# A change to a kernel

A Trainium2 kernel in Tile for eight cores. Each change is traced through the code before it is run; then its result is given, and at the end why.

## The inputs

From the reference program:

~~~python
D_MODEL = 1024
BATCH = 1
SEQ = 256
DEPTH = 2
GRID_W = 64
CTX_LEN = 256
Q_BLOCK = 128
EPS = 1e-6
ROPE_BASE = 10000.0
N_MOD = 6
SC_WIDTH = D_MODEL // 2
SC_IN = 3 * SC_WIDTH
SC_KERNEL = 3
MLA_V = 128
MLA_NOPE = 128
MLA_ROPE = 64
MLA_HEADS = (D_MODEL - SC_WIDTH) // MLA_V
MLA_Q_RANK = 3 * D_MODEL // 8
MLA_KV_RANK = D_MODEL // 4
EVEN_IN = SC_IN + MLA_Q_RANK + MLA_KV_RANK + MLA_ROPE
MLA_SCALE = (MLA_NOPE + MLA_ROPE) ** -0.5
DIFF_WIDTH = 3 * D_MODEL // 4
DIFF_HEAD = 64
DIFF_HEADS = DIFF_WIDTH // (2 * DIFF_HEAD)
DIFF_SCALE = DIFF_HEAD ** -0.5
FNET_WIDTH = D_MODEL - DIFF_WIDTH
FNET_GROUPS = 4
FNET_GROUP_DIM = FNET_WIDTH // FNET_GROUPS
ODD_IN = 3 * DIFF_WIDTH + FNET_WIDTH
D_FF = ((8 * D_MODEL // 3 + 127) // 128) * 128
N_EXPERTS = 8
TOP_K = 2
kernel_name = 'hybrid_diffusion_conv_mla_diffattn_fnet_moe'
_drawn_inputs = setup_float32
def setup_float32(seed: int = 0) -> dict:
    key = jax.random.key(0)
    ks = iter(list(jax.random.split(key, 32)))
    ne, no = (DEPTH + 1) // 2, DEPTH // 2
    D, F, E = D_MODEL, D_FF, N_EXPERTS
    def nrm(shape, std):
        return std * jax.random.normal(next(ks), shape, jnp.float32)
    def gain(shape):
        return 1.0 + nrm(shape, 0.02)
    return {
        'x': nrm((BATCH, SEQ, D), 1.0),
        'c': nrm((BATCH, D), 1.0),
        'ctx': nrm((BATCH, CTX_LEN, D), 1.0),
        'c_ctx': nrm((D,), 1.0),
        'ev_mod_w': nrm((ne, D, N_MOD * D), 0.5 * D ** -0.5),
        'ev_mod_b': nrm((ne, N_MOD * D), 0.02),
        'ev_norm_g': gain((ne, 4, D)),
        'ev_w_in': nrm((ne, D, EVEN_IN), D ** -0.5),
        'ev_conv_w': nrm((ne, SC_KERNEL, SC_WIDTH), SC_KERNEL ** -0.5),
        'ev_q_norm_g': gain((ne, MLA_Q_RANK)),
        'ev_w_uq': nrm((ne, MLA_Q_RANK, MLA_HEADS * (MLA_NOPE + MLA_ROPE)), MLA_Q_RANK ** -0.5),
        'ev_kv_norm_g': gain((ne, MLA_KV_RANK)),
        'ev_w_ukv': nrm((ne, MLA_KV_RANK, MLA_HEADS * (MLA_NOPE + MLA_V)), MLA_KV_RANK ** -0.5),
        'ev_w_out': nrm((ne, D, D), D ** -0.5),
        'ev_ffn_gate': nrm((ne, D, F), D ** -0.5),
        'ev_ffn_up': nrm((ne, D, F), D ** -0.5),
        'ev_ffn_down': nrm((ne, F, D), F ** -0.5),
        'od_mod_w': nrm((no, D, N_MOD * D), 0.5 * D ** -0.5),
        'od_mod_b': nrm((no, N_MOD * D), 0.02),
        'od_norm_g': gain((no, 4, D)),
        'od_w_in': nrm((no, D, ODD_IN), D ** -0.5),
        'od_lambda': nrm((no, 4, DIFF_HEAD), 0.1),
        'od_subln_g': gain((no, 2 * DIFF_HEAD)),
        'od_w_out': nrm((no, D, D), D ** -0.5),
        'od_router': nrm((no, D, E), D ** -0.5),
        'od_exp_gate': nrm((no, E, D, F), D ** -0.5),
        'od_exp_up': nrm((no, E, D, F), D ** -0.5),
        'od_exp_down': nrm((no, E, F, D), F ** -0.5),
    }
def setup_float32(seed=0):
    import zlib
    import numpy as np
    out = dict(_drawn_inputs(seed))
    spreads = {}
    factors = {'ev_q_norm_g': 4.879, 'ev_kv_norm_g': 7.227, 'od_subln_g': 4.159}
    for name, (base, spread) in spreads.items():
        noise = np.random.default_rng([zlib.crc32(name.encode()), seed]).standard_normal(out[name].shape)
        drawn = base * np.exp(spread * noise) if base else spread * noise
        out[name] = __import__('jax').numpy.asarray(drawn.astype(out[name].dtype))
    for name, factor in factors.items():
        out[name] = (out[name] * factor).astype(out[name].dtype)
    return out
def setup_inputs():
    return {k: jnp.asarray(v).astype(jnp.bfloat16) for k, v in setup_float32(0).items()}
~~~

## The kernel

This version passes the check below. Parts that the changes do not touch are left out, as marked.

~~~python
import math
from contextlib import ExitStack
import numpy as np
import ml_dtypes
import concourse.bass as bass
from concourse import mybir
ACT = mybir.ActivationFunctionType
ALU = mybir.AluOpType
AX = mybir.AxisListType
BF = mybir.dt.bfloat16
F32 = mybir.dt.float32
FH = mybir.dt.float16
# ... lines 13 to 17 left out
ds = bass.ds
# ... lines 19 to 30 left out
def _tables():
    t = {}
    p = np.arange(128)
    eye = np.eye(128)
    pair = (p[:, None] % 64 == p[None, :] % 64).astype(float)
    quad = (p[:, None] % 32 == p[None, :] % 32).astype(float)
    onesbd = np.ones((128, 128))
    ltri = (p[:, None] < p[None, :]).astype(float)
    swap = np.zeros((128, 128))
    for i in range(128):
        swap[(i // 64) * 64 + (i + 32) % 64, i] = 1.0
    iota = np.broadcast_to(np.arange(256.0), (128, 256))
    k = np.arange(64)
    ang = 2 * np.pi * np.outer(k, k) / 64
    c64, s64 = np.cos(ang) / 8, np.sin(ang) / 8
    bd = np.zeros((128, 256))
    for g in range(2):
        bd[g * 64:g * 64 + 64, g * 64:g * 64 + 64] = c64
        bd[g * 64:g * 64 + 64, 128 + g * 64:128 + g * 64 + 64] = s64
    sel16 = np.zeros((128, 8, 64))
# ... lines 51 to 59 stand in the diff
    cos, sin = np.cos(a), np.sin(a)
    kp = np.zeros((8, 64, 128))
    for r in range(8):
        kp[r, :32, 0:32] = cos[r * 32:r * 32 + 32]
        kp[r, :32, 32:64] = cos[r * 32:r * 32 + 32]
        kp[r, :32, 64:96] = -sin[r * 32:r * 32 + 32]
        kp[r, :32, 96:128] = sin[r * 32:r * 32 + 32]
        kp[r, 32:, 0:64] = 1.0
    t["kp"] = kp.astype(np.float32)
    cT = np.concatenate([cos.T, cos.T], 0)
    sT = np.concatenate([-sin.T, sin.T], 0)
    qp = np.zeros((2, 64, 2, 128))
# ... lines 72 to 74 left out
    t["qp"] = qp.astype(np.float32)
    t["rd"] = np.concatenate([np.concatenate([cT, cT], 0), np.concatenate([sT, sT], 0)], 1).astype(np.float32)
    kk = np.arange(256)
    ang = 2 * np.pi * np.outer(kk, kk) / 256
    cc, ss = np.cos(ang) / 16, -np.sin(ang) / 16
    dft = np.zeros((8, 128, 2, 2, 32))
    for r in range(8):
        for i in range(2):
            dft[r, :, i, 0] = cc[i * 128:i * 128 + 128, r * 32:r * 32 + 32]
            dft[r, :, i, 1] = ss[i * 128:i * 128 + 128, r * 32:r * 32 + 32]
    t["dft"] = dft.astype(ml_dtypes.bfloat16)
    return t
def kernel(tc, ins, outs):
    nc = tc.nc
    V, S, G, PE, SP = nc.vector, nc.scalar, nc.gpsimd, nc.tensor, nc.sync
    pid = nc.partition_id()
    half = pid % 2
    hd = pid // 2
    own_half = pid // 4
    tb = {k: nc.inline_tensor(v, name="tb_" + k) for k, v in _tables().items()}
    def after(dma, anchor):
        tc.add_manual_dep(dma.ins, anchor.ins.name, mybir.DependencyInfo(mybir.DependencyClass.Sync, mybir.DependencyReason.DATA), reason="pace")
        return dma
    with ExitStack() as es:
        big = es.enter_context(tc.sbuf_pool(name="big", bufs=1))
        sm = es.enter_context(tc.sbuf_pool(name="sm", bufs=1))
# ... lines 101 to 103 left out
        def ps(shape, dt=F32):
            n = 512 if dt == F32 else 1024
            return pp.tile([128, n], dt, name="bank", tag="bank")
        OV1, AW, OV2, CM, LR, LRN = 0, 49152, 94208, 139264, 161280, 27904
        def bt(shape, name, off, dt=BF):
# ... lines 109 to 112 left out
            def tile(self, shape, dt, name):
                n = 4 if dt == F32 else 2
                for d in shape[1:]:
                    n *= d
                n = (n + 31) // 32 * 32
                o = self.o
                self.o += n
                assert self.o <= self.end, (name, self.o - self.end)
                return big.tile(shape, dt, name=name, offset=o)
        la, lc = Arena(AW, 45056), Arena(OV2 + 35840, 9216)
        LH = 14400
        lbe, lbl, lb = Arena(LR, LH), Arena(LR, LH), Arena(LR + LH, LRN - LH)
        m1w = bt([128, 8, 256], "m1w", OV1)
        xin = bt([128, 4, 1024], "xin", OV1 + 4096)
        xn = bt([128, 4, 1024], "xn", OV1 + 12288, FH)
        hT = bt([128, 8, 512], "hT", OV1 + 20480, FH)
        wlow = bt([128, 8, 704], "wlow", OV1 + 28672)
        evr = bt([128, 8, 512], "evr", OV1 + 39936)
        odm = bt([128, 8, 768], "odm", OV2)
        wcv = bt([128, 8, 384], "wcv", OV2 + 12288)
        fg = bt([128, 8, 352], "fg", OV2 + 18432)
        fu = bt([128, 8, 352], "fu", OV2 + 24064)
        fd = bt([128, 3, 1024], "fd", OV2 + 29696)
        com = bt([128, 6144], "com", CM, FH)
        zall = com[:, :].rearrange("p (R f) -> p R f", R=8)
        frv = com[:, 0:4096].rearrange("p (R f) -> p R f", R=8)
        atr = bt([128, 8, 64], "atr", CM + 12288, FH)
# ... lines 140 to 153 stand in the diff
        S.dma_start(out=c2[:, 0, :], in_=ins["c"][0].rearrange("(p k) -> p k", p=128))
        S.dma_start(out=c2[:, 1, :], in_=ins["c_ctx"].rearrange("(p k) -> p k", p=128))
        S.dma_start(out=cf[:], in_=tb["cf"][:, :])
        SP.dma_start(out=m1w[:], in_=ins["ev_mod_w"][0].rearrange("(p k) f -> p k f", p=128)[:, :, ds(pid * 256, 256)])
        xo64 = lbe.tile([64, 1024], BF, name="xo64")
        SP.dma_start(out=xo64[0:32, :], in_=ins["x"][0, ds(pid * 32, 32), :])
        SP.dma_start(out=xo64[32:64, :], in_=ins["ctx"][0, ds(pid * 32, 32), :])
        br = lb.tile([1, 768], BF, name="br")
# ... lines 162 to 168 stand in the diff
        wukv = la.tile([128, 2, 256], BF, name="wukv")
# ... lines 170 to 181 stand in the diff
            after(SP.dma_start(out=wuq[:, :, 0:192], in_=uqr[:, :, ds(hd * 192, 192)]), anchor)
            after(SP.dma_start(out=wuq[:, :, 192:224], in_=uqr[:, :, ds(hd * 192 + 160, 32)]), anchor)
# ... lines 184 to 202 stand in the diff
                for v, t in enumerate((ins["x"], ins["ctx"])):
                    p0 = h * 64 + v * 32
                    after(SP.dma_start(out=xo[p0:p0 + 32, :], in_=t[0, ds(pid * 32, 32), h * 512:h * 512 + 512]), anchor)
        def load_odm(anchor):
            omr = ins["od_mod_w"][0].rearrange("(p k) f -> p k f", p=128)
            for i in range(4):
                after(SP.dma_start(out=odm[:, 2 * i:2 * i + 2], in_=omr[:, 2 * i:2 * i + 2]), anchor)
            after(SP.dma_start(out=brod[:], in_=ins["od_mod_b"][0:1, :]), anchor)
        def load_og(anchor):
            after(SP.dma_start(out=fd[:, 0:2, :], in_=ins["ev_ffn_down"][0, 0:256].rearrange("(k p) f -> p k f", p=128)), anchor)
            after(SP.dma_start(out=fd[0:96, 2, :], in_=ins["ev_ffn_down"][0, 256:352]), anchor)
            for nm, i in (("og1", 1), ("og2", 2), ("og3", 3)):
                t = (lbl if nm != "og3" else sm).tile([128, 256], BF, name=nm)
                for q in range(4):
                    after(SP.dma_start(out=t[q * 32:q * 32 + 32, :], in_=ins["od_norm_g"][0, i:i + 1, q * 256:q * 256 + 256].broadcast_to([32, 256])), anchor)
                ngs[nm] = t
            after(SP.dma_start(out=rob[:], in_=ins["od_router"][0].rearrange("(k p) e -> p k e", p=128)), anchor)
        def load_ffn(anchor):
            after(SP.dma_start(out=fg[:], in_=ins["ev_ffn_gate"][0].rearrange("(k p) f -> p k f", p=128)), anchor)
            after(SP.dma_start(out=fu[:], in_=ins["ev_ffn_up"][0].rearrange("(k p) f -> p k f", p=128)), anchor)
        wgt = [bt([128, 8, 256], f"wg{i}", OV1 + i * 4096) for i in range(11)]
        gr = ins["od_exp_gate"][0, 0].rearrange("(k p) f -> p k f", p=128)
        ur = ins["od_exp_up"][0, 0].rearrange("(k p) f -> p k f", p=128)
        dr = ins["od_exp_down"][0, 0].rearrange("(k p) f -> p k f", p=128)
        def load_wg(i, anchor):
            after(SP.dma_start(out=wgt[i][:], in_=gr[:, :, i * 256:i * 256 + 256]), anchor)
        idh = sm.tile([128, 128], FH, name="idh")
        V.tensor_copy(idh[:], ident)
        ones = sm.tile([1, 32], BF, name="ones")
        V.memset(ones[:], 0.0)
        zer = sm.tile([128, 128], BF, name="zer")
# ... lines 234 to 237 left out
        def rstd(ssum, inv, name, p=128, n=1, lo=0, dep=None):
            ms = wk.tile([128, 4], F32, name="ms")
            m_ = V.tensor_scalar(ms[lo:lo + p, :n], ssum, inv, EPS, ALU.mult, ALU.add)
            if dep is not None:
                after(m_, dep)
            rs = wk.tile([128, 4], F32, name="rs")
            G.tensor_tensor(out=rs[lo:lo + p, :n], in0=ms[lo:lo + p, :n], in1=mhalf[lo:lo + p, :n], op=ALU.pow)
            return rs
        cc_cm = tc.collective(replica_groups=GROUPS, shared_outs=[t[:] for t in (mA, evall, odall, com, atr, cvr, h2a)], sems=8)
        cc = cc_cm.__enter__()
        semi = [0]
        def xchg(cc, out, in_, **pat):
            s = cc.sems[semi[0]]
            semi[0] += 1
            inc = cc.remote_dma_broadcast_einops(out, in_, remote_sem=s, **pat)
            cc.wait_inc(s, inc, acquire=[out])
        AG = dict(repeat="R p f -> S p R f")
        A2A = dict(rearrange="R p S f -> S p R f")
        th = sm.tile([128, 2, 8], F32, name="th")
        anc_th = S.activation(th[:], c2[:], ACT.Tanh, scale=0.5)
        after(S.dma_start(out=rows[0:8, :], in_=ins["ev_norm_g"][0, 0].rearrange("(k p) -> k p", p=128)), anc_th)
        after(S.dma_start(out=rows[11:17:2, :], in_=ins["ev_q_norm_g"][0].rearrange("(k p) -> k p", p=128)), anc_th)
        after(S.dma_start(out=rows[12:16:2, :], in_=ins["ev_kv_norm_g"][0].rearrange("(k p) -> k p", p=128)), anc_th)
        after(S.dma_start(out=rows[8:11, :], in_=ins["ev_conv_w"][0][:, ds(hd * 128, 128)]), anc_th)
        after(S.dma_start(out=rows[17:18, :], in_=ins["od_subln_g"][0:1, :]), anc_th)
        sc_ = sm.tile([128, 2, 8], F32, name="sc_")
        V.scalar_tensor_tensor(sc_[:], th[:], 1.0, c2[:], ALU.add, ALU.mult)
        sl = sm.tile([128, 4, 8], BF, name="sl")
        V.tensor_scalar(sl[:, 0:2], sc_[:], 0.5, None, ALU.mult)
        V.scalar_tensor_tensor(sl[:, 2:4], sc_[:], 0.5, sl[:, 0:2], ALU.mult, ALU.subtract)
        pm = ps([128, 2, 4])
        pmv = pm[:, 0:8].rearrange("p (j v) -> p j v", v=4)
        for j in range(2):
            for k in range(8):
                PE.matmul(pmv[:, j, :], lhsT=m1w[:, k, j * 128:j * 128 + 128], rhs=sl[:, :, k], start=k == 0, stop=False)
            PE.matmul(pmv[:, j, :], lhsT=br[:, j * 128:j * 128 + 128], rhs=ones[:, 0:4], start=False, stop=True)
# ... lines 274 to 281 stand in the diff
        V.tensor_copy(rowT[:], prow[:, 0:32])
# ... lines 283 to 289 stand in the diff
        S.activation(jz[0:64, :], xo64[:], ACT.Square, accum_out=so1[:])
        ro = rstd(so1[:], 1.0 / 1024, "own", p=64)
        xnf = lbe.tile([64, 1024], F32, name="xnf")
        V.tensor_scalar(xnf[:], xo64[:], ro[0:64, 0:1], None, ALU.mult)
        pxo = ps([128, 512])
        for k in range(8):
            PE.transpose(pxo[:, k * 64:k * 64 + 64], xnf[:, k * 128:k * 128 + 128], eyef[0:64, 0:64])
        hf = lbe.tile([128, 8, 2, 32], F32, name="hf")
        hhl = lbe.tile([128, 2, 8, 64], FH, name="hhl")
        V.tensor_tensor(hf[:], pxo[:].rearrange("p (k v t) -> p k v t", k=8, v=2), A1[:].unsqueeze(3).broadcast_to([128, 8, 2, 32]), ALU.mult)
        V.tensor_tensor(hf[:], hf[:], mAv[:, 0:8, :].unsqueeze(3).broadcast_to([128, 8, 2, 32]), ALU.add)
        hff = hf[:].rearrange("p k v t -> p k (v t)")
        V.tensor_copy(hhl[:, 0], hff)
        V.tensor_tensor(hhl[:, 1], hff, hhl[:, 0], ALU.subtract)
        pz = ps([128, 512])
        for n_ in range(16):
            k, a = n_ // 2, n_ % 2
            PE.matmul(pz[0:64, 0:384], lhsT=hhl[:, a, k, :], rhs=wlow[:, k, 0:384], start=n_ == 0, stop=n_ == 15)
            PE.matmul(pz[64:128, 0:320], lhsT=hhl[:, a, k, :], rhs=wlow[:, k, 384:704], start=n_ == 0, stop=n_ == 15)
        Z = lb.tile([128, 384], F32, name="Z")
        V.memset(Z[:], 0.0)
        sz = sm.tile([128, 1], F32, name="sz")
# ... lines 312 to 326 stand in the diff
        zf_ = lb.tile([128, 384], F32, name="zf_")
        zs = lb.tile([128, 2, 384], FH, name="zs")
        V.tensor_tensor(zf_[:].rearrange("p (a t) -> p a t", a=6), pzt[:, 0:384].rearrange("p (a t) -> p a t", a=6), rowT[:, 11:17].unsqueeze(2).broadcast_to([128, 6, 64]), ALU.mult)
        V.tensor_copy(zs[:, 0], zf_[:])
        anc_z = V.tensor_tensor(zs[:, 1], zf_[:], zs[:, 0], ALU.subtract)
        xchg(cc, zall, zs[:].rearrange("p a f -> p (a f)"), **AG)
        load_mid(anc_z)
        ss = sm.tile([128, 4], F32, name="ss4")
        for i in range(4):
            junk = junks[i % 2]
            if i % 2 == 0:
# ... lines 338 to 346 stand in the diff
            o = (k % 2) * 512
            for i in range(4):
                PE.transpose(pt[:, o + i * 128:o + i * 128 + 128], xn[:, i, k * 128:k * 128 + 128], idh[:])
            for v in range(2):
                src, dst = pt[:, o + v * 256:o + v * 256 + 256], hT[:, k, v * 256:v * 256 + 256]
                if (2 * k + v) % 5 < 3:
                    e = V.tensor_scalar(dst, src, A1[:, k, v:v + 1], mAv[:, k, v:v + 1], ALU.mult, ALU.add)
# ... lines 354 to 359 stand in the diff
        rof = sm.tile([128, 8, 8], F32, name="rof")
        for c in range(2):
            for v in range(2):
                anc_c0 = (S.copy if c else V.tensor_copy)(zc[:, c, v, :].rearrange("p (R t) -> p R t", R=8), zv[:, :, c, 1, v * 32:v * 32 + 32])
        load_odm(anc_c0)
        load_ffn(anc_c0)
        pq, ppe, pk, pv = ps([128, 256]), ps([64, 512]), ps([128, 512]), ps([128, 512])
        zw = com[:, :].rearrange("p (R a c u t) -> p R a c u t", R=8, a=2, c=3, u=2)
        for n_ in range(6):
            c, a = n_ // 2, n_ % 2
            f = dict(start=n_ == 0, stop=n_ == 5)
            PE.matmul(pq[:, 0:256], lhsT=wuq[:, c, 0:128], rhs=zw[:, ds(half * 4, 4), a, c, 0, :], **f)
        for n_ in range(6):
            c, a = n_ // 2, n_ % 2
            f = dict(start=n_ == 0, stop=n_ == 5)
            PE.matmul(ppe[0:64, 0:256], lhsT=wuq[:, c, 128:192], rhs=zw[:, ds(half * 4, 4), a, c, 0, :], **f)
        for n_ in range(6):
            c, a = n_ // 2, n_ % 2
            f = dict(start=n_ == 0, stop=n_ == 5)
            PE.matmul(ppe[0:64, 256:384], lhsT=wuq[:, c, 192:256], rhs=zw[:, ds(half * 4, 4), a, c, 0, 0:32], **f)
# ... lines 380 to 383 left out
        G.tensor_tensor(out=kpe[:], in0=zw[0:64, :, 0, 2, 1, :].rearrange("p R (v t) -> p v R t", v=2), in1=zw[0:64, :, 1, 2, 1, :].rearrange("p R (v t) -> p v R t", v=2), op=ALU.add)
        kpef = kpe[:].rearrange("p v R t -> p (v R t)")
# ... lines 386 to 390 left out
        V.tensor_copy(qT[:], pq[:, 0:256].rearrange("p (R v t) -> p v R t", R=4, v=2))
        kT = lc.tile([128, 2, 8, 32], F32, name="kT")
        S.copy(kT[:], pk[:].rearrange("p (R v t) -> p v R t", R=8, v=2))
# ... lines 394 to 404 left out
        kTf = kT[:].rearrange("p v R t -> p (v R t)")
        qTf = qT[:].rearrange("p v R t -> p v (R t)")
# ... lines 407 to 410 left out
        def softmax(psrc, n, scale, out):
            mx = wk.tile([128, 1], F32, name="mx")
            V.reduce_max(mx[:], psrc, axis=AX.X)
            V.tensor_scalar(mx[:], mx[:], -scale, None, ALU.mult)
            sm_ = wk.tile([128, 1], F32, name="smx")
            S.activation(out, psrc, ACT.Exp, bias=mx[:], scale=scale, accum_out=sm_[:])
# ... lines 417 to 419 left out
        P = lc.tile([128, 768], FH, name="P")
        for (o, n, src) in ((0, 512, sl_[:]), (512, 256, sc2_[:, 0:256])):
            rc = softmax(src, n, MLA_SCALE, P[:, o:o + n])
            V.tensor_scalar(P[:, o:o + n], P[:, o:o + n], rc[:], None, ALU.mult)
        ppt = ps([128, 768], FH)
        PT = lc.tile([128, 6, 128], FH, name="PT")
# ... lines 426 to 428 left out
        S.copy(PT[:, 4:6].rearrange("p a b -> p (a b)"), ppt[:, 512:768])
        po = ps([128, 256])
        for i in range(4):
            PE.matmul(po[:, 0:128], lhsT=Vt[:, i, :], rhs=PT[:, i, :], start=i == 0, stop=i == 3)
        for i in range(2):
            PE.matmul(po[:, 128:256], lhsT=Vt[:, 2 + i, :], rhs=PT[:, 4 + i, :], start=i == 0, stop=i == 1)
        ats = la.tile([128, 8, 2, 32], FH, name="ats")
        pov = po[:, 0:256].rearrange("p (v R t) -> p R v t", v=2, R=4)
# ... lines 437 to 506 stand in the diff
        py = ps([128, 512])
        for i in range(8):
            if i < 4:
                lh = cvr[:, 2 * i:2 * i + 2, :].rearrange("p a t -> p (a t)")
            else:
# ... lines 512 to 514 left out
        def sumsq_rstd(src, mat, n):
            jk = ps([128, 512])
            s1 = wk.tile([128, 1], F32, name="s1")
            a = S.activation(jk[:, 0:n], src, ACT.Square, accum_out=s1[:])
            pr = ps([128, 1])
            PE.matmul(pr[:, 0:1], lhsT=mat, rhs=s1[:], start=True, stop=True)
            return rstd(pr[:, 0:1], 1.0 / 1024, "n"), a
        def add_norm(py, xres, Gv, mat, n, xname, pool):
# ... lines 523 to 526 left out
            V.scalar_tensor_tensor(x1[:], t[:, 0:n], rs[:, 0:1], xres[:], ALU.mult, ALU.add)
            return x1, a
        def norm_mod(x1, SCv, SHv, mat, n, hdst):
# ... lines 530 to 532 left out
            V.scalar_tensor_tensor(hdst, t[:, 0:n], rs[:, 0:1], SHv[:], ALU.mult, ALU.add)
        def to_T2(h, name):
            pt = ps([128, 512], FH)
            for j in range(4):
                PE.transpose(pt[:, j * 128:j * 128 + 128], h[:, j * 128:j * 128 + 128], idh[:])
            hs = lbl.tile([128, 2, 4, 64], FH, name=name)
            ptv = pt[:, 0:512].rearrange("p (j h t) -> p h j t", j=4, h=2)
            V.tensor_copy(hs[:, 0], ptv[:, 0])
            S.copy(hs[:, 1], ptv[:, 1])
            return hs
        x1, anc_a = add_norm(py[:], xo, G1, pairm, 512, "x1", la)
        h2 = lbl.tile([128, 512], FH, name="h2")
# ... lines 545 to 552 stand in the diff
        for c in range(3):
            w = fw[c]
            pg, pu = ps([128, 512]), ps([128, 512])
            for k in range(8):
                anc_g = PE.matmul(pg[0:w, :], lhsT=fg[:, k, c * 128:c * 128 + w], rhs=h2v[:, :, k, :], start=k == 0, stop=k == 7)
                if c == 0 and k == 0:
                    for i in range(11):
                        load_wg(i, anc_g)
            for k in range(8):
                PE.matmul(pu[0:w, :], lhsT=fu[:, k, c * 128:c * 128 + w], rhs=h2v[:, :, k, :], start=k == 0, stop=k == 7)
            sg = wsg.tile([128, 512], FH, name="sg")
            anc_b = S.activation(sg[0:w, :], pg[0:w, :], ACT.Silu)
            V.tensor_tensor(hid[0:w, c, :], pu[0:w, :], sg[0:w, :], ALU.mult)
        fsd = bt([128, 8, 512], "fsd", OV2, FH)
        fsv = fsd[:].rearrange("p S (j h t) -> p S j h t", j=4, h=2)
        for k in range(8):
# ... lines 569 to 575 left out
            else:
                S.copy(fsv[:, :, k % 4, k // 4, :], pdv)
        xchg(cc, frv, fsd[:], **A2A)
        dm1 = sm.tile([1, 1], F32, name="dm1")
        S.activation(dm1[:], hid[0:1, 2, 511:512], ACT.Exp)
        SH1 = bc2(False, 0, lbl, "SH1")
        SC1 = bc2(False, 1, lbl, "SC1", ngs["og0"], True)
        cc_cm.__exit__(None, None, None)
        l1, l1b = Arena(LR + LH, LRN - LH), Arena(LR, LH)
        lamt = l1.tile([128, 256], BF, name="lamt")
        after(SP.dma_start(out=lamt[:], in_=ins["od_lambda"][0].rearrange("a d -> (a d)").unsqueeze(0).broadcast_to([128, 256])), anc_b)
        rdt = l1.tile([128, 512], F32, name="rdt")
        after(SP.dma_start(out=rdt[:], in_=tb["rd"][:, :]), anc_b)
        dft = l1.tile([128, 2, 2, 32], BF, name="dft")
        after(SP.dma_start(out=dft[:], in_=tb["dft"][ds(pid, 1)].rearrange("o p a b f -> (o p) a b f")), anc_b)
        h1a = bt([128, 8, 512], "h1a", CM + 13824, FH)
        dd_cm = tc.collective(replica_groups=GROUPS, shared_outs=[t[:] for t in (h1a,)], sems=1)
        cc = dd_cm.__enter__()
# ... lines 594 to 599 left out
        for j in range(4):
            for R in range(8):
                anc_f = PE.matmul(pf[:, j * 128:j * 128 + 128], lhsT=frr[:, R, j, :], rhs=ident, start=R == 0, stop=R == 7)
                if j == 0 and R == 0:
                    wqkv = bt([128, 8, 384], "wqkv", OV2 + 18432)
# ... lines 605 to 615 left out
        at1 = bt([128, 8, 32], "at1", CM, FH)
# ... lines 617 to 620 left out
        cc = ee_cm.__enter__()
        semi[0] = 0
        OG1 = bc4(2, "OG1", ngs["og1"])
        OSH2 = bc4(3, "OSH2")
        OSC2 = bc4(4, "OSC2", ngs["og2"], True)
        OG2 = bc4(5, "OG2", ngs["og3"])
        x2q = l1b.tile([128, 256], F32, name="x2q")
        for q in range(4):
            e = (V, G)[q % 2]
# ... lines 630 to 637 left out
        V.tensor_scalar(nlam[:], lw[:, 3:4], lw[:, 2:3], -LAM_INIT, ALU.subtract, ALU.add)
        gsub = sm.tile([128, 1], F32, name="gsub")
        V.tensor_scalar(gsub[:], rowT[:, 17:18], 1.0 - LAM_INIT, None, ALU.mult)
        V.tensor_copy(rof[:], rob[:])
        def warm(n, lh, rh):
            sb_ = ps([128, 512])
            for _ in range(n):
                PE.matmul(sb_[:], lhsT=lh, rhs=rh, start=True, stop=True)
        h1f = h1s[:].rearrange("p h j t -> p (h j t)")
        warm(8, h1f[:, 0:128], h1f)
# ... lines 648 to 657 stand in the diff
                for i in range(4):
# ... lines 659 to 677 stand in the diff
        V.tensor_tensor(qT1[:], ra[:, 0].rearrange("p R t -> p (R t)"), rb[:, 0].rearrange("p R t -> p (R t)"), ALU.add)
        V.tensor_tensor(kT1[:, :, 0, :], ra[:, 1], rb[:, 1], ALU.add)
        S.copy(kT1[:, :, 1, :], pk1v[:, :, 1, :])
        kT1f = kT1[:].rearrange("p R v t -> p (R v t)")
        for i in range(4):
            for k in range(8):
                for g in range(2):
                    PE.matmul(pv1[g * 64:g * 64 + 64, i * 128:i * 128 + 128], lhsT=h1v[:, 2 * i + g, k, :], rhs=wqkv[:, k, 256:384], start=k == 0, stop=k == 7)
        Vt1 = l1.tile([128, 4, 128], FH, name="Vt1")
        S.copy(Vt1[:].rearrange("p a b -> p (a b)"), pv1[:])
        on = l1.tile([128, 2, 128], F32, name="on")
# ... lines 689 to 696 left out
        for n_ in range(4):
            qt, m = n_ // 2, n_ % 2
            e = l1b.tile([128, 512], FH, name=f"e{m}{qt}")
# ... lines 700 to 702 left out
            dg = l1b.tile([128, 128], FH, name=f"dg{n_}")
# ... lines 704 to 706 left out
        for c in range(2):
            for k in range(8):
                PE.matmul(pfz[:, c * 256:c * 256 + 256], lhsT=wfn[:, k, c * 128:c * 128 + 128], rhs=h1v[:, :, k, 0:32], start=k == 0, stop=k == 7)
        zf = l1.tile([128, 2, 256], FH, name="zf")
# ... lines 711 to 756 left out
        norm_mod(x3, OSC2, OSH2, quadm, 256, h3[:])
        h3b = l1.tile([128, 256], BF, name="h3b")
        S.copy(h3b[:], h3[:])
        h3s = bt([16, 2, 1032], "h3s", CM + 17792)
        p3 = ps([128, 256])
        for j in range(2):
            PE.transpose(p3[:, j * 128:j * 128 + 128], h3[:, j * 128:j * 128 + 128], eyef)
# ... lines 764 to 775 left out
        V.tensor_tensor(gd[:, 0], m8[:, :, 1], m8[:, :, 0], ALU.subtract)
        anc_e = S.activation(gd[:, 1], gd[:, 0], ACT.Exp)
        V.tensor_scalar(gd[:, 2], gd[:, 1], 1.0, None, ALU.add)
# ... lines 779 to 784 left out
            V.tensor_scalar(gb[:, a, :], lg[:, a, :], m8[:, a, 1:2], gd[:, 1, a:a + 1], ALU.is_equal, ALU.mult)
        anc_s = V.tensor_tensor(h3s[:, :, 1024:1032], ga[:], gb[:], ALU.add)
        for a in range(2):
            for g in range(2):
                pe_ = ps([128, 512])
# ... lines 790 to 796 stand in the diff
        for t in pgs + mb:
            after(PE.matmul(t[:], lhsT=zer[:], rhs=cb[:, 0:512], start=True, stop=True), anc_s)
        hs = bt([128, 8, 256], "hs", CM + 13824)
        msd = bt([128, 8, 256], "msd", CM + 17920)
        dm2 = sm.tile([1, 1], F32, name="dm2")
        S.activation(dm2[:], h3s[0:1, 1, 1031:1032], ACT.Silu)
        wdt = [bt([128, 2, 1024], f"wd{i}", OV2 + i * 4096) for i in range(11)]
        for i in range(4):
            after(SP.dma_start(out=wdt[i][:], in_=dr[:, 2 * i:2 * i + 2, :]), anc_k)
        mo = Arena(LR, LRN)
        mo2 = Arena(LR + 16384, 8192)
# ... lines 808 to 814 stand in the diff
        ppos = ps([128, 8])
        for i in range(2):
            PE.matmul(ppos[:, 2:3], lhsT=onesbd, rhs=mk[:, i:i + 1], start=i == 0, stop=i == 1)
        PE.matmul(ppos[:, 0:2], lhsT=ltri, rhs=mk[:], start=True, stop=False)
        PE.matmul(ppos[:, 1:2], lhsT=onesbd, rhs=mk[:, 0:1], start=False, stop=True)
        cnt = sm.tile([128, 1], mybir.dt.int32, name="cnt")
        V.tensor_scalar(cnt[:], ppos[:, 2:3], 1.0, 2.0, ALU.add, ALU.max)
# ... lines 822 to 827 left out
        V.scalar_tensor_tensor(posm[:], ppos[:, 0:2], 1.0, mk[:], ALU.add, ALU.mult)
        V.tensor_scalar(posm[:], posm[:], -1.0, None, ALU.add)
        sel = mo.tile([128, 2, 256], BF, name="sel")
        selg = mo.tile([128, 2, 256], BF, name="selg")
        for g in range(2):
            V.tensor_scalar(sel[:, g, :], iota, posm[:, g:g + 1], None, ALU.is_equal)
# ... lines 834 to 836 left out
        for q in range(4):
            (V.tensor_copy if q % 2 else S.copy)(hs[:, 2 * q:2 * q + 2, :].rearrange("p a b -> p (a b)"), pgs[q][:])
        for g in range(2):
            G.tensor_scalar(selg[:, g, :], sel[:, g, :], ge[:, g:g + 1], 1.0, ALU.mult, ALU.mult)
        sgt = mo.tile([128, 2, 256], BF, name="sgt")
        hm = mo.tile([128, 22, 256], BF, name="hm")
        for f in range(22):
            pb_ = mb[f % 3]
            pg, pu = pb_[:, 0:256], pb_[:, 256:512]
# ... lines 846 to 904 left out
~~~

## The check

Each version is built for the chip and then run in the instruction-level simulator with its race detector on. The run must end, and the outputs must be finite and agree with the reference within bounds. A version can fail by a data race, a semaphore race, a deadlock, NaN or inf, wrong values, a read of memory that it has not written, or a refusal by the build. The simulator fills memory that was never written with NaN and refuses most reads of bytes that still belong to an earlier tile. Tile gives a tile its slot at its first write; tiles of one tag take their slots in the order in which the code first writes them, while other ready work may be reordered; a deadlock over slots is found when the kernel is built. The race detector takes semaphore waits and drains, with what follows from them, as order. Queue order serves between TensorE's matmuls and transposes, except in the row-tile case below; on another engine it does not order a compute instruction's write after an earlier compute instruction's read, whatever the distance. It also counts as data races, when nothing orders them, two engines on one PSUM bank and 32-partition quadrant, reads included; two matmuls from different row tiles of one tiling mode into one bank and quadrant; and two Pool instructions in which different Q7 cores both read or both write the same 16 partitions, the cores being counted from each operand's start partition. A wait on an engine's compute instruction covers its earlier compute instructions. Most reads of SBUF or PSUM bytes last written under another tensor's name are refused, padding included.

## Change 1, to the kernel above

~~~diff
--- before.py
+++ after.py
@@ -51,9 +51,9 @@
     for r in range(8):
         sel16[4 * r:4 * r + 4:2, r, :32] = 1
         sel16[4 * r + 1:4 * r + 4:2, r, 32:] = 1
-    t["cb"] = np.concatenate([eye, swap, iota, bd, sel16.reshape(128, 512)], 1).astype(ml_dtypes.bfloat16)
+    t["cb"] = np.concatenate([eye, swap, iota, bd, sel16.reshape(128, 512), onesbd, ltri], 1).astype(ml_dtypes.bfloat16)
     rd = np.where(p < 64, 1.0 / 384, 1.0 / 256)[:, None]
-    t["cf"] = np.concatenate([pair, quad, onesbd, ltri, eye, rd, np.full((128, 8), -0.5)], 1).astype(np.float32)
+    t["cf"] = np.concatenate([pair, quad, eye, rd, np.full((128, 8), -0.5)], 1).astype(np.float32)
     inv = 10000.0 ** (-np.arange(16) / 16.0)
     tok = np.arange(256)
     a = np.concatenate([(tok // 64)[:, None] * inv, (tok % 64)[:, None] * inv], 1)
@@ -140,14 +140,15 @@
         cvr = bt([128, 8, 32], "cvr", CM + 13312, FH)
         h2a = bt([128, 8, 512], "h2a", CM + 13824, FH)
         mA = sm.tile([128, 8, 4], F32, name="mA")
-        evall = sm.tile([32, 2, 512], BF, name="evall")
-        odall = sm.tile([32, 2, 768], BF, name="odall")
-        cb = sm.tile([128, 1280], BF, name="cb")
-        cf = sm.tile([128, 649], F32, name="cf")
+        evall = sm.tile([32, 512], FH, name="evall")
+        odall = sm.tile([32, 768], FH, name="odall")
+        cb = sm.tile([128, 1536], BF, name="cb")
+        cf = sm.tile([128, 393], F32, name="cf")
         ident, swap, iota, bd = cb[:, 0:128], cb[:, 128:256], cb[:, 256:512], cb[:, 512:768]
         sel16 = cb[0:32, 768:1280].rearrange("p (r j) -> p r j", r=8)
-        pairm, quadm, onesbd, ltri, eyef = (cf[:, i * 128:i * 128 + 128] for i in range(5))
-        rdim, mhalf = cf[:, 640:641], cf[:, 641:649]
+        pairm, quadm, eyef = (cf[:, i * 128:i * 128 + 128] for i in range(3))
+        onesbd, ltri = cb[:, 1280:1408], cb[:, 1408:1536]
+        rdim, mhalf = cf[:, 384:385], cf[:, 385:393]
         c2 = sm.tile([128, 2, 8], BF, name="c2")
         rows = lb.tile([32, 128], BF, name="rows")
         V.memset(rows[:], 1.0)
@@ -162,7 +163,7 @@
         SP.dma_start(out=br[:, 0:256], in_=ins["ev_mod_b"][0:1, ds(pid * 256, 256)])
         SP.dma_start(out=cb[:], in_=tb["cb"][:, :])
         winr = ins["ev_w_in"][0].rearrange("(k p) f -> p k f", p=128)
-        for k in range(0, 4, 2):
+        for k in range(0, 8, 2):
             SP.dma_start(out=wlow[:, k:k + 2], in_=winr[:, k:k + 2, 1536:2240])
         kp = lb.tile([128, 128], F32, name="kp")
         wuq = la.tile([128, 3, 256], BF, name="wuq")
@@ -170,12 +171,12 @@
         qp = lb.tile([64, 2, 128], F32, name="qp")
         rob = sm.tile([128, 8, 8], BF, name="rob")
         def load_early(anchor):
-            for k in range(4, 8, 2):
-                after(SP.dma_start(out=wlow[:, k:k + 2], in_=winr[:, k:k + 2, 1536:2240]), anchor)
             after(SP.dma_start(out=kp[64:128, :], in_=tb["kp"][ds(pid, 1)].rearrange("o p f -> (o p) f")), anchor)
             xsrc = [(ins["x"], 0), (ins["x"], 128), (ins["ctx"], 0), (ins["ctx"], 128)]
             for i, (t, o) in enumerate(xsrc):
                 after(SP.dma_start(out=xin[:, i, :], in_=t[0, o:o + 128, :]), anchor)
+            after(SP.dma_start(out=evr[:], in_=ins["ev_mod_w"][0].rearrange("(p k) f -> p k f", p=128)[:, :, ds(pid * 512 + 2048, 512)]), anchor)
+            after(SP.dma_start(out=br[:, 256:768], in_=ins["ev_mod_b"][0:1, ds(pid * 512 + 2048, 512)]), anchor)
             for j in (2, 1, 0):
                 after(SP.dma_start(out=wcv[:, :, j * 128:j * 128 + 128], in_=winr[:, :, ds(hd * 128 + j * 512, 128)]), anchor)
             uqr = ins["ev_w_uq"][0].rearrange("(c p) f -> p c f", p=128)
@@ -184,19 +185,17 @@
             after(SP.dma_start(out=wuq[:, :, 224:256], in_=uqr[:, :, ds(hd * 192 + 128, 32)]), anchor)
             after(SP.dma_start(out=wukv[:], in_=ins["ev_w_ukv"][0].rearrange("(c p) f -> p c f", p=128)[:, :, ds(hd * 256, 256)]), anchor)
             after(SP.dma_start(out=qp[:], in_=tb["qp"][ds(half, 1)].rearrange("o p a f -> (o p) a f")), anchor)
-            after(SP.dma_start(out=evr[:], in_=ins["ev_mod_w"][0].rearrange("(p k) f -> p k f", p=128)[:, :, ds(pid * 512 + 2048, 512)]), anchor)
-            after(SP.dma_start(out=br[:, 256:768], in_=ins["ev_mod_b"][0:1, ds(pid * 512 + 2048, 512)]), anchor)
+            for nm, key, i in (("ng1", "ev_norm_g", 1), ("ng2", "ev_norm_g", 2), ("ng3", "ev_norm_g", 3), ("og0", "od_norm_g", 0)):
+                t = la.tile([128, 512], BF, name=nm)
+                for h in range(2):
+                    after(SP.dma_start(out=t[h * 64:h * 64 + 64, :], in_=ins[key][0, i:i + 1, h * 512:h * 512 + 512].broadcast_to([64, 512])), anchor)
+                ngs[nm] = t
         ngs = {}
         wout = la.tile([128, 8, 1024], BF, name="wout0")
         xo = la.tile([128, 512], BF, name="xo")
         brod = lb.tile([1, 768], BF, name="brod")
         def load_mid(anchor):
             wr = ins["ev_w_out"][0].rearrange("(k p) f -> p k f", p=128)
-            for nm, key, i in (("ng1", "ev_norm_g", 1), ("ng2", "ev_norm_g", 2), ("ng3", "ev_norm_g", 3), ("og0", "od_norm_g", 0)):
-                t = la.tile([128, 512], BF, name=nm)
-                for h in range(2):
-                    after(SP.dma_start(out=t[h * 64:h * 64 + 64, :], in_=ins[key][0, i:i + 1, h * 512:h * 512 + 512].broadcast_to([64, 512])), anchor)
-                ngs[nm] = t
             for i in range(4):
                 after(SP.dma_start(out=wout[:, 2 * i:2 * i + 2], in_=wr[:, 2 * i:2 * i + 2]), anchor)
             for h in range(2):
@@ -274,8 +273,19 @@
         m1s = sm.tile([128, 4], F32, name="m1s")
         V.tensor_copy(m1s[:].rearrange("p (j v) -> p j v", v=2), pmv[:, :, 0:2])
         anc_m = V.tensor_tensor(m1s[:].rearrange("p (j v) -> p j v", v=2), m1s[:].rearrange("p (j v) -> p j v", v=2), pmv[:, :, 2:4], ALU.add)
-        load_early(anc_m)
         xchg(cc, mA[:], m1s[:], **AG)
+        def mods_nat(w, ncol, bias, pool, name):
+            dst = pool.tile([4, ncol], FH, name=name)
+            for o in range(0, ncol, 512):
+                n = min(512, ncol - o)
+                pt = ps([4, 512])
+                for k in range(8):
+                    PE.matmul(pt[0:4, 0:n], lhsT=sl[:, :, k], rhs=w[:, k, o:o + n], start=k == 0, stop=False)
+                PE.matmul(pt[0:4, 0:n], lhsT=ones[:, 0:4], rhs=bias[:, o:o + n], start=False, stop=True)
+                S.copy(dst[:, o:o + n], pt[0:4, 0:n])
+            return dst
+        evs = mods_nat(evr, 512, br[:, 256:768], sm, "evs")
+        xchg(cc, evall[:], evs[:], repeat="R p f -> S (R p) f")
         prow = ps([128, 32], BF)
         PE.transpose(prow[:, 0:32], rows[:], ident[0:32, 0:32])
         rowT = sm.tile([128, 32], F32, name="rowT")
@@ -283,7 +293,8 @@
         mAv = mA[:].rearrange("p R (j v) -> p (R j) v", v=2)
         A1 = sm.tile([128, 8, 2], F32, name="A1")
         for v in range(2):
-            V.scalar_tensor_tensor(A1[:, :, v], mAv[:, 8:16, v], 1.0, rowT[:, 0:8], ALU.add, ALU.mult)
+            anc_A = V.scalar_tensor_tensor(A1[:, :, v], mAv[:, 8:16, v], 1.0, rowT[:, 0:8], ALU.add, ALU.mult)
+        load_early(anc_A)
         junks = [lbe.tile([128, 1024], BF, f"junk{i}") for i in range(2)]
         jz = junks[0]
         so1 = sm.tile([64, 1], F32, name="so1")
@@ -312,15 +323,15 @@
         jz = ps([128, 512])
         S.activation(jz[0:64, 0:384], pz[0:64, 0:384], ACT.Square, accum_out=sz[0:64, :])
         S.activation(jz[64:128, 0:256], pz[64:128, 0:256], ACT.Square, accum_out=sz[64:128, :])
-        rz = rstd(sz[:], rdim, "z")
-        anc_rz = V.tensor_scalar(Z[0:64, :], pz[0:64, 0:384], rz[0:64, 0:1], None, ALU.mult)
-        S.activation(Z[64:128, 0:256], pz[64:128, 0:256], ACT.Copy, scale=rz[64:128, 0:1])
         r1 = lb.tile([128, 64], F32, name="r1")
         r2 = lb.tile([128, 64], F32, name="r2")
         V.tensor_tensor(r1[64:128, :], pz[64:128, 256:320], kp[64:128, 0:64], ALU.mult)
         V.tensor_tensor(r2[64:128, 0:32], pz[64:128, 288:320], kp[64:128, 64:96], ALU.mult)
         V.tensor_tensor(r2[64:128, 32:64], pz[64:128, 256:288], kp[64:128, 96:128], ALU.mult)
         V.tensor_tensor(Z[64:128, 256:320], r1[64:128, :], r2[64:128, :], ALU.add)
+        rz = rstd(sz[:], rdim, "z")
+        anc_rz = V.tensor_scalar(Z[0:64, :], pz[0:64, 0:384], rz[0:64, 0:1], None, ALU.mult)
+        S.activation(Z[64:128, 0:256], pz[64:128, 0:256], ACT.Copy, scale=rz[64:128, 0:1])
         pzt = ps([128, 384])
         for c in range(3):
             PE.transpose(pzt[:, c * 128:c * 128 + 128], Z[:, c * 128:c * 128 + 128], eyef)
@@ -338,9 +349,12 @@
                 S.activation(junk[:], xin[:, i, :], ACT.Square, accum_out=ss[:, i:i + 1])
             else:
                 V.scalar_tensor_tensor(junk[:], xin[:, i, :], 1.0, xin[:, i, :], ALU.mult, ALU.mult, accum_out=ss[:, i:i + 1])
-        rs4 = rstd(ss[:, 0:4], 1.0 / 1024, "x", n=4, dep=anc_rz)
+        rs4 = rstd(ss[:, 0:4], 1.0 / 1024, "x", n=4)
         for i in range(4):
-            V.tensor_scalar(xn[:, i, :], xin[:, i, :], rs4[:, i:i + 1], None, ALU.mult)
+            if i % 2 == 0:
+                S.activation(xn[:, i, :], xin[:, i, :], ACT.Copy, scale=rs4[:, i:i + 1])
+            else:
+                G.tensor_scalar(xn[:, i, :], xin[:, i, :], rs4[:, i:i + 1], 1.0, ALU.mult, ALU.mult)
         for k in range(8):
             if k % 2 == 0:
                 pt = ps([128, 2, 512], FH)
@@ -354,6 +368,55 @@
                 else:
                     e = S.activation(dst, src, ACT.Identity, bias=mAv[:, k, v:v + 1], scale=A1[:, k, v:v + 1])
                 after(e, anc_z)
+        def modv(d, src, ng, plus1):
+            if ng is None:
+                S.copy(d, src)
+            elif plus1:
+                V.scalar_tensor_tensor(d, src, 1.0, ng, ALU.add, ALU.mult)
+            else:
+                V.tensor_tensor(d, src, ng, ALU.mult)
+        def bc2(ev, m, pool, name, ng=None, plus1=False):
+            pt = ps([128, 512])
+            for u in range(1 if ev else 2):
+                for h in range(2):
+                    c = 2 * m + h
+                    o = pt[h * 64:h * 64 + 64, :]
+                    if ev:
+                        PE.matmul(o, lhsT=sel16[:, c, :], rhs=evall[:], start=True, stop=True)
+                    else:
+                        e = 2 * c + u
+                        PE.matmul(o[:, u * 256:u * 256 + 256], lhsT=sel16[:, e // 3, :], rhs=odall[:, (e % 3) * 256:(e % 3) * 256 + 256], start=True, stop=True)
+            d = pool.tile([128, 512], F32, name=name)
+            modv(d[:], pt[:], ng and ng[:], plus1)
+            return d
+        def bc4(m, name, ng=None, plus1=False):
+            pt = ps([128, 256])
+            for q in range(4):
+                e = 4 * m + q
+                PE.matmul(pt[q * 32:q * 32 + 32, 0:256], lhsT=sel16[:, e // 3, 0:32], rhs=odall[:, (e % 3) * 256:(e % 3) * 256 + 256], start=True, stop=True)
+            d = sm.tile([128, 256], F32, name=name)
+            modv(d[:], pt[:, 0:256], ng and ng[:], plus1)
+            return d
+        G1 = bc2(True, 0, la, "G1", ngs["ng1"])
+        SH2 = bc2(True, 1, la, "SH2")
+        SC2 = bc2(True, 2, la, "SC2", ngs["ng2"], True)
+        G2 = bc2(True, 3, la, "G2", ngs["ng3"])
+        pb, pc, pu = ps([128, 256]), ps([128, 256]), ps([128, 256])
+        for j, pt in ((2, pu), (1, pc), (0, pb)):
+            for k in range(8):
+                PE.matmul(pt[:, 0:256], lhsT=wcv[:, k, j * 128:j * 128 + 128], rhs=hT[:, k, ds(half * 256, 256)], start=k == 0, stop=k == 7)
+        us = lb.tile([128, 256], F32, name="us")
+        S.copy(us[:], pu[:, 0:256])
+        cu = lb.tile([128, 258], F32, name="cu")
+        V.memset(cu[:], 0.0)
+        V.tensor_tensor(cu[:, 1:257], pc[:, 0:256], us[:], ALU.mult)
+        cv = lb.tile([128, 256], F32, name="cv")
+        V.tensor_scalar(cv[:], cu[:, 1:257], rowT[:, 9:10], None, ALU.mult)
+        V.scalar_tensor_tensor(cv[:], cu[:, 0:256], rowT[:, 8:9], cv[:], ALU.mult, ALU.add)
+        V.scalar_tensor_tensor(cv[:], cu[:, 2:258], rowT[:, 10:11], cv[:], ALU.mult, ALU.add)
+        cvs = la.tile([128, 8, 32], FH, name="cvs")
+        V.tensor_tensor(cvs[:].rearrange("p s t -> p (s t)"), cv[:], pb[:, 0:256], ALU.mult)
+        xchg(cc, cvr[:], cvs[:], **A2A)
         zv2 = zall.rearrange("p R (a c u t) -> p a R c u t", a=2, c=3, u=2)
         zv = zv2[:, 0]
         zc = la.tile([128, 2, 2, 256], BF, name="zc")
@@ -437,70 +500,6 @@
         V.tensor_copy(ats[:, 0:4], pov)
         S.copy(ats[:, 4:8], pov)
         xchg(cc, atr[:], ats[:].rearrange("p s v t -> p s (v t)"), **A2A)
-        pb, pc, pu = ps([128, 256]), ps([128, 256]), ps([128, 256])
-        for j, pt in ((2, pu), (1, pc), (0, pb)):
-            for k in range(8):
-                PE.matmul(pt[:, 0:256], lhsT=wcv[:, k, j * 128:j * 128 + 128], rhs=hT[:, k, ds(half * 256, 256)], start=k == 0, stop=k == 7)
-        us = lb.tile([128, 256], F32, name="us")
-        S.copy(us[:], pu[:, 0:256])
-        cu = lb.tile([128, 258], F32, name="cu")
-        V.memset(cu[:], 0.0)
-        V.tensor_tensor(cu[:, 1:257], pc[:, 0:256], us[:], ALU.mult)
-        cv = lb.tile([128, 256], F32, name="cv")
-        V.tensor_scalar(cv[:], cu[:, 1:257], rowT[:, 9:10], None, ALU.mult)
-        V.scalar_tensor_tensor(cv[:], cu[:, 0:256], rowT[:, 8:9], cv[:], ALU.mult, ALU.add)
-        V.scalar_tensor_tensor(cv[:], cu[:, 2:258], rowT[:, 10:11], cv[:], ALU.mult, ALU.add)
-        cvs = la.tile([128, 8, 32], FH, name="cvs")
-        V.tensor_tensor(cvs[:].rearrange("p s t -> p (s t)"), cv[:], pb[:, 0:256], ALU.mult)
-        xchg(cc, cvr[:], cvs[:], **A2A)
-        def mods_nat(w, ncol, bias, name):
-            dst = lbl.tile([4, 2, ncol], BF, name=name)
-            for o in range(0, ncol, 512):
-                n = min(512, ncol - o)
-                pt = ps([4, 512])
-                for k in range(8):
-                    PE.matmul(pt[0:4, 0:n], lhsT=sl[:, :, k], rhs=w[:, k, o:o + n], start=k == 0, stop=False)
-                PE.matmul(pt[0:4, 0:n], lhsT=ones[:, 0:4], rhs=bias[:, o:o + n], start=False, stop=True)
-                V.tensor_copy(dst[:, 0, o:o + n], pt[0:4, 0:n])
-                V.tensor_tensor(dst[:, 1, o:o + n], pt[0:4, 0:n], dst[:, 0, o:o + n], ALU.subtract)
-            return dst
-        evs = mods_nat(evr, 512, br[:, 256:768], "evs")
-        xchg(cc, evall[:], evs[:], repeat="R p a f -> S (R p) a f")
-        def modv(d, src, ng, plus1):
-            if ng is None:
-                S.copy(d, src)
-            elif plus1:
-                V.scalar_tensor_tensor(d, src, 1.0, ng, ALU.add, ALU.mult)
-            else:
-                V.tensor_tensor(d, src, ng, ALU.mult)
-        def bc2(ev, m, pool, name, ng=None, plus1=False):
-            pt = ps([128, 512])
-            for u in range(1 if ev else 2):
-                for a in range(2):
-                    for h in range(2):
-                        c = 2 * m + h
-                        o = pt[h * 64:h * 64 + 64, :]
-                        if ev:
-                            PE.matmul(o, lhsT=sel16[:, c, :], rhs=evall[:, a, :], start=a == 0, stop=a == 1)
-                        else:
-                            e = 2 * c + u
-                            PE.matmul(o[:, u * 256:u * 256 + 256], lhsT=sel16[:, e // 3, :], rhs=odall[:, a, (e % 3) * 256:(e % 3) * 256 + 256], start=a == 0, stop=a == 1)
-            d = pool.tile([128, 512], F32, name=name)
-            modv(d[:], pt[:], ng and ng[:], plus1)
-            return d
-        def bc4(m, name, ng=None, plus1=False):
-            pt = ps([128, 256])
-            for q in range(4):
-                e = 4 * m + q
-                for a in range(2):
-                    PE.matmul(pt[q * 32:q * 32 + 32, 0:256], lhsT=sel16[:, e // 3, 0:32], rhs=odall[:, a, (e % 3) * 256:(e % 3) * 256 + 256], start=a == 0, stop=a == 1)
-            d = sm.tile([128, 256], F32, name=name)
-            modv(d[:], pt[:, 0:256], ng and ng[:], plus1)
-            return d
-        G1 = bc2(True, 0, la, "G1", ngs["ng1"])
-        SH2 = bc2(True, 1, la, "SH2")
-        SC2 = bc2(True, 2, la, "SC2", ngs["ng2"], True)
-        G2 = bc2(True, 3, la, "G2", ngs["ng3"])
         atx = la.tile([128, 4, 1, 64], FH, name="atx")
         anc_t = V.tensor_copy(atx[:], atr[:].rearrange("p (h o) t -> p h o t", o=2)[:, :, ds(own_half, 1), :])
         load_og(anc_t)
@@ -545,8 +544,8 @@
         norm_mod(x1, SC2, SH2, pairm, 512, h2[:])
         h2s = to_T2(h2, "h2s")
         xchg(cc, h2a[:], h2s[:].rearrange("p h j t -> p (h j t)"), **AG)
-        ods = mods_nat(odm, 768, brod, "ods")
-        xchg(cc, odall[:], ods[:], repeat="R p a f -> S (R p) a f")
+        ods = mods_nat(odm, 768, brod, lbl, "ods")
+        xchg(cc, odall[:], ods[:], repeat="R p f -> S (R p) f")
         h2v = h2a[:].rearrange("p R (k t) -> p R k t", k=8)
         hid = la.tile([128, 3, 512], FH, name="hid")
         fw = (128, 128, 96)
@@ -648,10 +647,9 @@
         h1v = h1a[:].rearrange("p R (k t) -> p R k t", k=8)
         pq1, pk1, pv1 = ps([128, 256]), ps([128, 512]), ps([128, 512])
         for k in range(8):
-            PE.matmul(pk1[:], lhsT=wqkv[:, k, 128:256], rhs=h1v[:, :, k, :], start=k == 0, stop=k == 7)
-        for k in range(8):
-            anc_h = PE.matmul(pq1[:, 0:256], lhsT=wqkv[:, k, 0:128], rhs=h1v[:, :, k, 0:32], start=k == 0, stop=k == 7)
+            e_ = PE.matmul(pk1[:], lhsT=wqkv[:, k, 128:256], rhs=h1v[:, :, k, :], start=k == 0, stop=k == 7)
             if k == 0:
+                anc_h = e_
                 wout1 = bt([128, 8, 1024], "wout1", OV2 + 28672)
                 wut = [bt([128, 8, 256], f"wu{i}", AW + i * 4096) for i in range(11)]
                 wr1 = ins["od_w_out"][0].rearrange("(k p) f -> p k f", p=128)
@@ -659,19 +657,22 @@
                     after(SP.dma_start(out=wout1[:, 2 * i:2 * i + 2], in_=wr1[:, 2 * i:2 * i + 2]), anc_h)
                 for i in range(8):
                     after(SP.dma_start(out=wut[i][:], in_=ur[:, :, i * 256:i * 256 + 256]), anc_h)
+        for k in range(8):
+            PE.matmul(pq1[:, 0:256], lhsT=wqkv[:, k, 0:128], rhs=h1v[:, :, k, 0:32], start=k == 0, stop=k == 7)
         qk = l1.tile([128, 2, 8, 32], FH, name="qk")
         pq1v = pq1[:, 0:256].rearrange("p (R t) -> p R t", R=8)
         pk1v = pk1[:].rearrange("p (R v t) -> p R v t", R=8, v=2)
+        psw = ps([128, 512])
+        S.copy(qk[:, 1], pk1v[:, :, 0, :])
+        PE.matmul(psw[:, 256:512], lhsT=swap, rhs=qk[:, 1].rearrange("p R t -> p (R t)"), start=True, stop=True)
         S.copy(qk[:, 0], pq1v)
-        S.copy(qk[:, 1], pk1v[:, :, 0, :])
-        psw = ps([128, 512])
-        PE.matmul(psw[:], lhsT=swap, rhs=qk[:].rearrange("p a R t -> p (a R t)"), start=True, stop=True)
+        PE.matmul(psw[:, 0:256], lhsT=swap, rhs=qk[:, 0].rearrange("p R t -> p (R t)"), start=True, stop=True)
         ra = l1b.tile([128, 2, 8, 32], F32, name="ra")
         rb = l1b.tile([128, 2, 8, 32], F32, name="rb")
         cosv = rdt[:, 0:256].rearrange("p (R t) -> p R t", R=8)
+        V.tensor_tensor(ra[:, 1], pk1v[:, :, 0, :], cosv, ALU.mult)
         V.tensor_tensor(ra[:, 0], pq1v, cosv, ALU.mult)
-        V.tensor_tensor(ra[:, 1], pk1v[:, :, 0, :], cosv, ALU.mult)
-        for j in range(2):
+        for j in (1, 0):
             V.tensor_tensor(rb[:, j].rearrange("p R t -> p (R t)"), psw[:, j * 256:j * 256 + 256], rdt[:, 256:512], ALU.mult)
         qT1 = l1.tile([128, 256], FH, name="qT1")
         kT1 = l1.tile([128, 8, 2, 32], FH, name="kT1")
@@ -790,7 +791,7 @@
                 for q in range(2):
                     o = (2 * g + q) * 32 + a * 16
                     PE.matmul(pe_[0:16, q * 256:q * 256 + 256], lhsT=ident[:, o:o + 16], rhs=h3b[:], start=True, stop=True)
-                after((S.copy if g else V.tensor_copy)(h3s[:, a, g * 512:g * 512 + 512], pe_[0:16, :]), anc_e if g else anc_s)
+                after((S.copy if g or a else V.tensor_copy)(h3s[:, a, g * 512:g * 512 + 512], pe_[0:16, :]), anc_e if g or a else anc_s)
         xchg(cc, h3r[:], h3s[:], repeat="R p a f -> S (R p) a f")
         pgs = [ps([128, 512]) for _ in range(4)]
         mb = [ps([128, 512]) for _ in range(3)]
@@ -808,7 +809,7 @@
         NS = 256
         ge = sm.tile([128, 2], F32, name="ge")
         V.tensor_copy(ge[:], h3r[:, :, 1024:1032][:, :, ds(pid, 1)].rearrange("p r o -> p (r o)"))
-        mk = sm.tile([128, 2], F32, name="mk")
+        mk = sm.tile([128, 2], BF, name="mk")
         anc_r = V.tensor_scalar(mk[:], ge[:], 0.0, None, ALU.is_gt)
         for i in range(4, 11):
             after(SP.dma_start(out=wdt[i][:], in_=dr[:, 2 * i:2 * i + 2, :]), anc_r)
~~~

### Trace

1. The hunks in order.
   - Tables: `cb` gains `onesbd, ltri` (1536 columns, bf16). `cf` drops them (393 columns).
   - Tiles: `evall` [32,512] and `odall` [32,768] become FH without the hi/lo axis. The slice constants of `cf` and `cb` move.
   - The initial `wlow` loop covers k 0..7.
   - `load_early` loses `wlow`, gains the `ng` loads, and its `evr` and `br[:, 256:768]` loads come sooner within it. `load_mid` loses the `ng` loads.
   - `load_early(anc_m)` goes. `mods_nat(evr, ...)` and the `evall` exchange now follow the `mA` exchange, and `load_early(anc_A)` follows A1.
   - The rope of rows 64..127 of Z comes before `rstd`.
   - `rs4` loses `dep`, and `xn` is made on ScalarE and GpSimd.
   - `modv`, `bc2`, `bc4`, G1..G2 and the convolution with its exchange move ahead of the MLA part.
   - `ods` follows the new `mods_nat` signature.
   - Odd block: k before q, and the swap matmul in two halves.
   - `h3s` copies change engine. `mk` becomes BF.

2. Constants. `cf` columns: pair 0:128, quad 128:256, eye 256:384, rd 384, mhalf 385:393. That is 3*128+1+8 = 393, and the slices agree. `cb`: 128+128+256+256+512 = 1280, then `onesbd` 1280:1408 and `ltri` 1408:1536. Both hold only 0 and 1, exact in bf16. `mk` is 0/1 and bf16 too, so `ppos` sums exactly in fp32 PSUM. This closes.

3. Space in `sm`, bytes per partition: evall 2048 to 1024, odall 3072 to 1536, cb +512, cf -1024, new `evs` +1024. The net falls. In `la` the four `ng` tiles are requested sooner, at 1024 bytes each, and the `Arena` total is the same.

4. Semaphore indices of the first collective. After: mA 0, evall 1, zall 2, cvr 3, atr 4, h2a 5, odall 6, frv 7. That is eight, matching `sems=8`. Every core issues them in the same order. The `repeat="R p f -> S (R p) f"` pattern gives 8*4 = 32 partitions of 512, the shape of `evall`.

5. Who writes `evr` before the new read? The tile is `evr = bt([128, 8, 512], "evr", OV1 + 39936)`. The moved call is `evs = mods_nat(evr, 512, br[:, 256:768], sm, "evs")`, right after `xchg(cc, mA[:], m1s[:], **AG)`. At o = 0, n = 512, its first matmul has k = 0: `lhsT=sl[:, :, 0]`, `rhs=evr[:, 0, 0:512]`. A middle trip reads `evr[:, 4, 0:512]`, the last `evr[:, 7, 0:512]`. Then the bias matmul reads `br[:, 256:768]` on partition 0.

6. The writers. The printed DMA into `evr` is `after(SP.dma_start(out=evr[:], ...), anchor)`, inside `def load_early(anchor)`. A def writes nothing until called. The sole printed call is now `load_early(anc_A)`, below the A1 loop. The order of the code is thus: `mA` exchange, `mods_nat` reading `evr`, `evall` exchange, `prow`, `rowT`, A1, and only then the DMA into `evr`.

7. Might a preload before `mods_nat` exist? The opening loads printed are c2, cf, m1w, xo64, `br[:, 0:256]`, cb and wlow. None names `evr`. The hunk around `br` prints its neighbours in full and puts only columns 0:256 in. `br[:, 256:768]` likewise has its sole printed writer in `load_early`. The lines left out before this point are outside the change, and in the earlier version `evr` was filled by `load_early(anc_m)`, long before the read near the end of the MLA part.

8. Could Tile's dependency tracking still put the DMA first? Dependencies are drawn from access history in code order: a read traced before a write gives write-after-read, so the DMA waits for the matmuls, not the reverse. `after(..., anc_A)` adds a further wait: anc_A reads `mAv` and `rowT`, which come later. So no schedule fills `evr` before PE reads it. Nor had its tile received a slot, since that comes at the first write. The bytes OV1+39936..48127 had no earlier tile: m1w ends at OV1+4096, and xin, xn, hT and wlow end at OV1+39936 (28672+8*704*2 = 39936). They are never-written memory, as are the 512 columns of `br`.

9. The remaining places, in brief. GpSimd's `tensor_scalar` for `xn` has SBUF operands only, so the Trainium skill's ban on GpSimd in PSUM is not touched. Odd `xn` tiles by GpSimd and even by ScalarE write disjoint i slices.

10. The Z reorder: `r1`, `r2` read `pz` and `kp` and write Z columns 256:320 of partitions 64..127. The ScalarE copy writes columns 0:256, so the two are disjoint. `kp` is loaded by `load_early` ahead of this read in the code, so that dependency holds.

11. The ng tiles: `ngs["ng1"]` is filled by the `load_early` call, which precedes `bc2(True, 0, ...)`; the dictionary is defined before the call. `wcv` is also loaded there before the convolution. `hT` is written in the k loop before it.

12. Odd block: `psw[:, 256:512]` and `psw[:, 0:256]` are each whole groups with start and stop, and nothing of the first is accumulated onto later, so the second's clearing of has_written bits leaves the first's data, as the Trainium skill states for `first_mm`. `anc_h = e_` is set at k = 0 before use in the same branch.

13. Weighing. The convolution move, constants and semaphore counts close. The read of `evr` and `br[:, 256:768]` ahead of their only load is certain on every schedule and on all eight cores, and comes early. NaN would follow into `evs` and `evall`, but the read itself is met first. The forecast is a refusal or failure as a read of memory that was never written.

Verdict before the run: it reads memory that it has not written, or goes out of bounds (chance of passing: 3 in 100).

### Result

The version read memory that it had not written, or went out of bounds.

~~~text
concourse.bass_interp.WorkerFailure: Worker process crashed during simulation: 1 (exit code 1), 2 (exit code 1), 3 (exit code 1), 4 (exit code 1), 6 (exit code 1), 7 (exit code 1)
Worker 1 raised RuntimeError: Attempt to read data for sbuf tensor evr_121 (id: 11) accessed memory that's uninitialized
(The other workers' errors are in this exception's `raised`, and on stderr.)
~~~

## Trying a fix

Steps 5 to 8 found this fault: the uninitialized read of `evr_121` that worker 1 reports is that of `mods_nat(evr, ...)`. Both `evr` and `br[:, 256:768]` need their loads ahead of it; `load_early` must stay behind `anc_A`, so the two loads join the opening ones.

~~~diff
--- before.py
+++ after.py
@@ -166,4 +166,6 @@
         for k in range(0, 8, 2):
             SP.dma_start(out=wlow[:, k:k + 2], in_=winr[:, k:k + 2, 1536:2240])
+        SP.dma_start(out=evr[:], in_=ins["ev_mod_w"][0].rearrange("(p k) f -> p k f", p=128)[:, :, ds(pid * 512 + 2048, 512)])
+        SP.dma_start(out=br[:, 256:768], in_=ins["ev_mod_b"][0:1, ds(pid * 512 + 2048, 512)])
         kp = lb.tile([128, 128], F32, name="kp")
         wuq = la.tile([128, 3, 256], BF, name="wuq")
@@ -176,6 +178,4 @@
             for i, (t, o) in enumerate(xsrc):
                 after(SP.dma_start(out=xin[:, i, :], in_=t[0, o:o + 128, :]), anchor)
-            after(SP.dma_start(out=evr[:], in_=ins["ev_mod_w"][0].rearrange("(p k) f -> p k f", p=128)[:, :, ds(pid * 512 + 2048, 512)]), anchor)
-            after(SP.dma_start(out=br[:, 256:768], in_=ins["ev_mod_b"][0:1, ds(pid * 512 + 2048, 512)]), anchor)
             for j in (2, 1, 0):
                 after(SP.dma_start(out=wcv[:, :, j * 128:j * 128 + 128], in_=winr[:, :, ds(hd * 128 + j * 512, 128)]), anchor)
~~~

Both writes now precede the reads in code order, so the matmuls wait for them. The bytes of `evr` start where `wlow` ends and stop below `AW`, and no space total or semaphore count changes. The remaining risk is a fault hidden so far: fp16 rounding without the low half, or a left-out fp32 use of the now bf16 `onesbd`. Those risks are modest, so a pass is likely. Chance of passing: 82 in 100.

The patched version passed the check.

The pass confirms that both loads now precede their readers, and that no hidden fault stops the check; the patched version was not run on a chip. It cures the fault. It gives up the pacing of the two loads by an anchor. No run tested the `br` line alone. That `load_early` "must stay behind `anc_A`" is too strong: by the code, the call could also stand above `mods_nat` with `anc_m` as its anchor, as before the change. That was not run.

## Why change 1 failed

The deciding rule, that dependencies follow the tile access history in traced order, belongs to Tile: defining a function moves no bytes, the call does. Before the change, `load_early(anc_m)` was called well before `mods_nat`, which protected both reads. A run on a chip would go wrong too: by the code, the matmuls would multiply whatever bytes SBUF held, and the modulation values would be wrong. Not run on a chip.

The trace in hindsight. The forecast was right. Steps 5 to 8 decided it, and they hold. Step 4 is right: "After: mA 0, evall 1, zall 2, cvr 3" gives the indices in the order of the code, and the eight exchanges agree with `sems=8`. Step 7 rested partly on left-out lines, and the message settles that doubt: nothing loaded `evr` earlier. The patched version settles the closings of steps 9 to 12 for the checker.

To carry over. When a change moves a use of a buffer, or the call of the helper that loads it, compare the position of the call, not of the helper's definition, with the first read.
